# A change to a kernel

A Trainium2 kernel in raw Bass for eight cores. Each change is traced through the code before it is run; then its result is given, and at the end why.

## The inputs

From the reference program:

~~~python
D_MODEL = 1024
BATCH = 1
SEQ = 1024
DEPTH = 1
HEAD_DIM = 64
NSA_HEADS = 8
NSA_KV = 2
SWA_HEADS = 8
SWA_KV = 2
SWA_WINDOW = 128
NSA_CMP_LEN = 32
NSA_CMP_STRIDE = 16
NSA_CMP_HIDDEN = 4 * HEAD_DIM
NSA_SEL_LEN = 64
NSA_TOP_N = 16
NSA_WINDOW = 512
BLOCK_Q = 128
SEL_Q_BLOCK = 64
D_FF = 4 * D_MODEL
LN_EPS = 1e-5
NEG_INF = -1e30
FORCE_SCORE = 1e9
NSA_Q = NSA_HEADS * HEAD_DIM
NSA_KVW = NSA_KV * HEAD_DIM
SWA_Q = SWA_HEADS * HEAD_DIM
SWA_KVW = SWA_KV * HEAD_DIM
IN_SIZES = (NSA_Q, NSA_KVW, NSA_KVW, NSA_KVW, NSA_KVW, NSA_KVW, NSA_KVW, 3 * NSA_HEADS, SWA_Q, SWA_KVW, SWA_KVW, D_MODEL, D_MODEL)
IN_COLS = sum(IN_SIZES)
kernel_name = "nsa_swa_sink_hybrid_deepnorm"
_drawn_inputs = setup_inputs
def setup_inputs(seed: int = 0) -> dict:
    key = jax.random.key(seed)
    ks = jax.random.split(key, 18)
    beta = (8.0 * DEPTH) ** -0.25
    def nrm(k, shape, scale):
        return jax.random.normal(k, shape, jnp.float32) * scale
    return {
        "x": nrm(ks[0], (BATCH, SEQ, D_MODEL), 1.0),
        "w_in": nrm(ks[1], (DEPTH, D_MODEL, IN_COLS), D_MODEL ** -0.5),
        "cmp_pos_k": nrm(ks[2], (DEPTH, NSA_CMP_LEN, HEAD_DIM), 0.02),
        "cmp_w1_k": nrm(ks[3], (DEPTH, NSA_CMP_LEN, HEAD_DIM, NSA_CMP_HIDDEN), (NSA_CMP_LEN * HEAD_DIM) ** -0.5),
        "cmp_w2_k": nrm(ks[4], (DEPTH, NSA_CMP_HIDDEN, HEAD_DIM), NSA_CMP_HIDDEN ** -0.5),
        "cmp_pos_v": nrm(ks[5], (DEPTH, NSA_CMP_LEN, HEAD_DIM), 0.02),
        "cmp_w1_v": nrm(ks[6], (DEPTH, NSA_CMP_LEN, HEAD_DIM, NSA_CMP_HIDDEN), (NSA_CMP_LEN * HEAD_DIM) ** -0.5),
        "cmp_w2_v": nrm(ks[7], (DEPTH, NSA_CMP_HIDDEN, HEAD_DIM), NSA_CMP_HIDDEN ** -0.5),
        "sink_logits": nrm(ks[8], (DEPTH, SWA_HEADS), 0.5),
        "w_branch_a": nrm(ks[9], (DEPTH, NSA_Q, D_MODEL), beta * NSA_Q ** -0.5),
        "w_branch_b": nrm(ks[10], (DEPTH, SWA_Q, D_MODEL), beta * SWA_Q ** -0.5),
        "w_out": nrm(ks[11], (DEPTH, D_MODEL, D_MODEL), beta * D_MODEL ** -0.5),
        "ln1_g": 1.0 + nrm(ks[12], (DEPTH, D_MODEL), 0.02),
        "ln1_b": nrm(ks[13], (DEPTH, D_MODEL), 0.02),
        "w_up": nrm(ks[14], (DEPTH, D_MODEL, D_FF), D_MODEL ** -0.5),
        "w_down": nrm(ks[15], (DEPTH, D_FF, D_MODEL), beta * D_FF ** -0.5),
        "ln2_g": 1.0 + nrm(ks[16], (DEPTH, D_MODEL), 0.02),
        "ln2_b": nrm(ks[17], (DEPTH, D_MODEL), 0.02),
    }
def setup_inputs(seed=0):
    import zlib
    import numpy as np
    out = dict(_drawn_inputs(seed))
    spreads = {}
    factors = {'cmp_pos_k': 8.0,
     'cmp_w1_k': 8.0,
     'cmp_w2_k': 7.933,
     'cmp_pos_v': 8.0,
     'cmp_w1_v': 3.642,
     'sink_logits': 8.0,
     'ln1_g': 2.774,
     'ln2_g': 8.172,
     'ln2_b': 8.219,
     'ln1_b': 6.667}
    for name, (base, spread) in spreads.items():
        noise = np.random.default_rng([zlib.crc32(name.encode()), seed]).standard_normal(out[name].shape)
        drawn = base * np.exp(spread * noise) if base else spread * noise
        out[name] = __import__('jax').numpy.asarray(drawn.astype(out[name].dtype))
    for name, factor in factors.items():
        out[name] = (out[name] * factor).astype(out[name].dtype)
    return out
~~~

## The kernel

This version passes the check below. Parts that the changes do not touch are left out, as marked.

~~~python
from contextlib import ExitStack
import numpy as np
import concourse.bass as bass
from concourse import mybir
F32 = mybir.dt.float32
F32R = mybir.dt.float32r
ALU = mybir.AluOpType
ACT = mybir.ActivationFunctionType
CORES = 8
P = 128
SEQ = 1024
D_MODEL = 1024
HEAD_DIM = 64
HEADS = 8
KV = 2
R = HEADS // KV
CMP_LEN = 32
CMP_STRIDE = 16
CMP_HIDDEN = 4 * HEAD_DIM
# ... lines 20 to 26 left out
HALF = 512
# ... lines 28 to 30 left out
CB = SEQ // CMP_STRIDE
CT = CMP_LEN * HEAD_DIM // P
# ... lines 33 to 41 left out
QUARTERS = [slice(q, q + QUARTER) for q in range(0, D_MODEL, QUARTER)]
# ... lines 43 to 60 left out
UNITS = ([(f"kv{i}", 2, 2 * P) for i in range(KT // 2)] + [("kb", KT, P)]
# ... lines 62 to 69 left out
U = {name: n for n, (name, _, _) in enumerate(UNITS)}
# ... lines 71 to 80 left out
    slots, before, uses, holder, count = [], [], [], {}, {}
# ... lines 82 to 97 left out
HI_SLOT, HI_BEFORE, _ = ring(HI_RING)
def attention_units():
    units, seg, block = [], 0, 0
    for kind, g in (("swa", 0), ("swa", 1), ("slc", 0), ("wc", 0), ("slc", 1), ("wc", 1)):
# ... lines 102 to 117 left out
OUT_BANK, GATE_BANK = 6, 7
PIECE_UNITS = [n for n, (name, _, _) in enumerate(UNITS) if name.startswith(("cmp_w1", "gate"))]
PIECES = 4 * len(PIECE_UNITS)
HIDDEN_PIECES = 4 * 4
# ... lines 122 to 128 left out
def attention_order():
    keys = [sum(n for _, _, n, _ in u["row"]) for u, _ in PARTS]
    work = {"project_kw": [6.4], "project_ks": [5.2] * 2,
            "scores": [0.08 * (len(u["row"]) - 1) + 2 * (n + 64 * (len(u["row"]) - 1)) / 2400 for (u, _), n in zip(PARTS, keys)], "maxima": [0.1 * len(u["row"]) + n / 960 for (u, _), n in zip(PARTS, keys)],
            "exp": [0.28 * len(u["row"]) + n / 1200 for (u, _), n in zip(PARTS, keys)], "sums": [0.07] * len(PARTS),
            "scale": [0.18 * len(u["row"]) + n / 1000 for (u, _), n in zip(PARTS, keys)],
            "turn": [0.43] * BLOCKS, "high": [0.48] * BLOCKS, "low": [0.6] * BLOCKS, "weigh": [0.43] * BLOCKS,
# ... lines 136 to 150 stand in the diff
    eager = {"split_high": -0.3, "split_low": -0.3, "pool_low": -0.3, "piece": -0.1, "branch_b": -0.1, "branch_a": -0.1,
             "project_kw": -0.2, "project_ks": -0.2}
    engine_of = {kind: engine for engine, kinds in engines.items() for kind in kinds}
# ... lines 154 to 165 left out
        for kind, parts in (("split_low", LOW_BY_VECTOR), ("pool_low", BESIDE_BY_POOL)):
            need[kind] = sum(part <= (n, half) for part in parts)
        return need
    def needs(kind, n):
        if kind in ("scores", "maxima", "exp", "sums", "scale"):
# ... lines 171 to 176 left out
        if kind in ("turn", "high", "low", "weigh"):
            u, i = ALL_BLOCKS[n]
            return {"turn": {"scale": u["part0"] + R, "low": n - 1, "cmp_low": 1, "ks_low": 2 * KV if n else 0},
                    "high": {"turn": n + 1, "weigh": n + 1 - PT_RING},
                    "low": {"high": n + 1},
                    "weigh": {"low": n + 1, "ks_low": 4 * KV, "out": u["step"] if u["opens"] and i == 0 else 0}}[kind]
        gate = n - HIDDEN_PIECES
        return {"project_kw": lambda: {"piece": HIDDEN_PIECES, **split(U["kw"], 1)},
                "project_ks": lambda: {"project_kw": 1, **split(U["ks"], 1)},
                "out_part": lambda: {"weigh": STEP_END[n] + 1, "out": n}, "out": lambda: {"out_part": n + 1},
                "o_high": lambda: {"out": n + 1}, "o_low": lambda: {"o_high": n + 1},
# ... lines 188 to 197 stand in the diff
                "exp_table": lambda: {"gelu_tanh": 1}, "sigmoid": lambda: {"exp": len(PARTS), "gate_out": 2 * (n + 1)},
                "gate_out": lambda: {"piece": HIDDEN_PIECES + KT * (n + 1), "compress": 1},
                "split_high": lambda: unit_end(HI_BEFORE[BESIDE[n][0]], HI_SLOT[BESIDE[n][0]]),
                "split_low": lambda: {"split_high": BESIDE.index(LOW_BY_VECTOR[n]) + 1},
                "pool_low": lambda: {"split_high": BESIDE.index(BESIDE_BY_POOL[n]) + 1},
                "branch_b": lambda: {"piece": PIECES, "maxima": len(PARTS), "o_low": n % (HEADS // 2) // 2 + 1,
# ... lines 204 to 217 left out
        _, _, engine, kind, n, start = min(ready)
# ... lines 219 to 225 left out
def layer(nc, x_t, x_own, key_token, query_token, weights, cmp_w2, cmp_pos, sinks, ln, out):
    ctx = ExitStack()
    base = 16512
    def sb(name, at, shape, dt=F32):
        return nc.alloc_sbuf_tensor_at(name, shape, dt, offset=base + int(at * 1024))
    def sem(name):
        return ctx.enter_context(nc.semaphore(name))
    ident = sb("ident", 0, [P, P])
# ... lines 234 to 239 left out
    pos_t = sb("pos_t", 0.75, [P, 2, CT])
# ... lines 241 to 275 left out
    TURNED_TOKENS = P * VALUE_KINDS.count(1)
    V_SLOT = [KV * sum(VALUE_KINDS[:b]) for b in range(KB + 1)]
    v_all = sb("v_all", 169, [P, V_SLOT[KB], 2 * HEAD_DIM], F32R)
# ... lines 279 to 294 stand in the diff
    q_st = {m: sb(f"q_st_{m}", QUERIES_AT + 4 * i, [P, HEADS, P], F32R) for i, m in enumerate(MIXERS)}
    q_rows = sb("q_rows", 202, [P, 2, HALF])
    t_slc = sb("t_slc", 202, [P, SEQ])
    w2 = sb("w2", 206, [P, 2, 3 * HEAD_DIM])
# ... lines 299 to 310 left out
    ps = ctx.enter_context(nc.psum_tensor("ps", [P, 8, HALF], F32))
    def wide(bank):
        return ps[:, bank:bank + 2, :].rearrange("p a b -> p (a b)")
    KC_BANK, VC_BANK, KB_BANK, Q_BANK, HIDDEN_BANK = 0, 2, 4, (5, 6), 7
    QT_BANK = {"swa": 4, "nsa": 7}
    GT_BANK, CMP_BANK, KW_BANK, KS_BANK = 4, 4, 2, 5
    IDLE_BANK = 7
    VT_BANK = 0
    VALUES = [((3,), 5), ((4,), 6), ((0, 1, 2), 1), ((5,), 2), ((6,), 0), ((7,), 1)]
# ... lines 320 to 327 left out
    unit_done = sem("unit_done")
# ... lines 329 to 331 left out
    xl_ready = sem("xl_ready")
    own_copied = sem("own_copied")
# ... lines 334 to 340 stand in the diff
    query_in = sem("query_in")
    key_in = sem("key_in")
# ... lines 343 to 345 left out
    t_slc_ready = sem("t_slc_ready")
    t_swa_ready = sem("t_swa_ready")
# ... lines 348 to 356 stand in the diff
    k_hi_ready = {what: sem(f"k_hi_ready_{what}") for what in KEYS}
    k_lo_ready = {what: sem(f"k_lo_ready_{what}") for what in KEYS}
# ... lines 359 to 362 left out
    hidden_copied = sem("hidden_copied")
    gelu_step = sem("gelu_step")
# ... lines 365 to 371 stand in the diff
    vt_done = sem("vt_done")
    vt_copied = sem("vt_copied")
# ... lines 374 to 423 left out
    def unit(buffers, slots, n):
        _, tiles, cols = UNITS[n]
# ... lines 426 to 445 left out
    def keys_out(what, bank, rows):
        if what == "win":
            return ps[rows, bank:bank + 2, 0:WIN_KEYS // 2]
        return ps[rows, bank, 0:min(HALF, KEYS[what][2])]
    def keys_in(keys, what, rows, g, half):
        if what == "slc":
# ... lines 452 to 457 stand in the diff
    def value_slots(group):
        blocks, bank = VALUES[group]
        first, end = V_SLOT[blocks[0]], V_SLOT[blocks[-1] + 1]
        return slice(first, end), ps[:, bank, 0:(end - first) * HEAD_DIM].rearrange("p (n d) -> p n d", d=HEAD_DIM)
    cmp_values = ps[0:CB, CMP_BANK, P:3 * P].rearrange("p (g d) -> p g d", g=KV)[:, :, HEAD_DIM:P]
# ... lines 463 to 465 left out
    def _(sp):
        def load_unit(n):
            if RAW_BEFORE[n] is not None:
                sp.wait_ge(unit_done, RAW_BEFORE[n] + 1)
# ... lines 470 to 473 left out
            elif n > INPUT_READ:
                sp.wait_ge(unit_done, INPUT_READ + 1)
# ... lines 476 to 495 left out
    def _(pool):
        pool.dma_start(pos_t[:, :, :], cmp_pos).then_inc(pos_in, 16)
# ... lines 498 to 500 left out
        pool.memset(ident[:, :], 0.0).then_inc(ident_step, 1)
        pool.wait_ge(ident_step, 1)
# ... lines 503 to 528 stand in the diff
        pool.wait_ge(key_in, 16)
        pool.tensor_scalar(t_slc[:, :], t_slc[:, :], query[:, :], -1.0, ALU.subtract, ALU.mult).then_inc(distance_step, 1)
        pool.wait_ge(distance_step, 1)
        pool.affine_select(out=t_slc[:, :], in_=t_slc[:, :], pattern=[[-1, SEQ]], compare_op=ALU.is_ge,
# ... lines 533 to 539 left out
        pool.wait_ge(unit_done, U["cmp_w1_3"] + 1)
# ... lines 541 to 547 left out
        def scale(u, r):
            pool.wait_ge(scale_ready, u["part0"] + r + 1)
            for i, (what, _, keys, at) in enumerate(u["row"]):
# ... lines 551 to 553 left out
                pool.tensor_scalar(row, row, row_s[:, c:c + 1],
                                   1.0 if what == "swa" else gate[:, column:column + 1],
                                   ALU.mult, ALU.mult).then_inc(probs_ready, 1)
        def split_half(n, half):
            tiles = halves_of(n)[half]
            pool.wait_ge(w_hi_ready, 2 * n + half + 1)
            pool.tensor_tensor(lo_of(n)[:, tiles], unit(w_raw, RAW_SLOT, n)[:, tiles], hi_of(n)[:, tiles],
                               ALU.subtract).then_inc(w_lo_by_pool, 1)
        for kind, n in ORDER["pool"]:
# ... lines 563 to 570 left out
    def _(act):
# ... lines 572 to 574 left out
        def split_half(n, half):
            act.wait_ge(w_loaded[RAW_SLOT[n]], 16 * (RAW_USE[n] + 1))
            done_before = HI_RING[HI_SLOT[n]][3]
            if HI_BEFORE[n] is not None:
                act.wait_ge(unit_done, HI_BEFORE[n] + 1)
            elif done_before:
                act.wait_ge(unit_done, done_before)
            tiles = halves_of(n)[half]
            act.activation(hi_of(n)[:, tiles], unit(w_raw, RAW_SLOT, n)[:, tiles], ACT.Copy).then_inc(w_hi_ready, 1)
        def keys_high(what, bank, copies=range(2 * KV), half=0):
            for copy in copies:
                g, to = divmod(copy, 2)
                rows = slice(g * HEAD_DIM, (g + 1) * HEAD_DIM)
                act.activation(keys_in(k_hi, what, slice(to * HEAD_DIM, (to + 1) * HEAD_DIM), g, half),
                               keys_out(what, bank, rows), ACT.Copy).then_inc(k_hi_ready[what], 1)
        def queries_high(m):
            act.wait_ge(q_turned, MIXERS.index(m) + 1)
            for head in range(HEADS):
                rows = slice((head % 2) * HEAD_DIM, (head % 2 + 1) * HEAD_DIM)
                act.activation(q_st[m][rows, head, :], ps[rows, QT_BANK[m], (head // 2) * P:(head // 2 + 1) * P],
                               ACT.Copy, scale=query_scale(m, head)).then_inc(q_hi_ready, 1)
        def values_high(group):
            if group < len(VALUES) - 1:
                act.wait_ge(v_done, group + 1)
            else:
                act.wait_ge(unit_done, U["v1"] + 1)
# ... lines 601 to 609 stand in the diff
            act.wait_ge(x_loaded[part], 16)
            act.activation(xh[:, k, cols], x_raw[:, k, cols], ACT.Copy).then_inc(xh_ready, 1)
# ... lines 612 to 621 stand in the diff
        keys_high("swa", KB_BANK)
        split(U["v0"])
        act.wait_ge(unit_done, U["q1"] + 1)
        act.activation(q_rows[:, 0, :], ps[:, Q_BANK[0], :], ACT.Copy).then_inc(q_copied[0], 1)
        for name in ("v1", "cmp_w1_0"):
            split(U[name])
# ... lines 628 to 652 stand in the diff
                           ACT.Copy).then_inc(cmp_hi_ready, 1)
            act.activation(v_cmp[:, :, 0:HEAD_DIM], cmp_values, ACT.Copy).then_inc(cmp_hi_ready, 1)
        def exponentials(u, r):
            for s, (what, _, keys, at) in enumerate(u["row"]):
# ... lines 657 to 663 left out
        def turned_high(t, u, i):
            rows = CB if u["blocks"][i][0] == "cmp" else P
# ... lines 666 to 668 left out
            act.activation(pt_hi[t % PT_RING][0:rows, :, :],
                           ps[0:rows, T_BANKS[t % 2], :].rearrange("p (r q) -> p r q", r=R),
                           ACT.Copy).then_inc(pt_hi_ready, 1)
        def output_part(step):
# ... lines 673 to 675 left out
            act.activation(o_part[:, :, :], ps[HEAD_DIM:P, OUT_BANK, :].rearrange("p (r q) -> p r q", r=R),
                           ACT.Copy).then_inc(o_part_ready, 1)
        def output_high(step):
            u = CLOSING[STEP_END[step]]
            tiles = slice(2 * u["g"], 2 * u["g"] + 2)
            act.wait_ge(o_ready, 2 * (step + 1))
            act.activation(o_hi[u["mixer"]][:, tiles, :], o_raw[u["mixer"]][:, tiles, :], ACT.Copy).then_inc(o_hi_ready, 1)
        def gate_out(c):
            act.wait_ge(unit_done, U["gate0"] + 2 * c + 2)
            if c == 0:
                act.wait_ge(cmp_done, 1)
            act.activation(sig[:, c * HALF:(c + 1) * HALF], ps[:, GATE_BANK, :], ACT.Copy).then_inc(gate_copied, 1)
        for kind, n in ORDER["act"]:
# ... lines 689 to 698 left out
            elif kind == "ks_high":
# ... lines 700 to 702 left out
                else:
                    act.wait_ge(unit_done, U["ks"] + 1)
                keys_high("slc", KS_BANK + half, [copy], half)
            elif kind == "kw_high":
                act.wait_ge(unit_done, U["kw"] + 1)
# ... lines 708 to 711 left out
            elif kind == "sigmoid":
                act.wait_ge(gate_copied, 2 * n + 2)
                cols = slice(n * D_MODEL, (n + 1) * D_MODEL)
                act.activation(sig[:, cols], sig[:, cols], ACT.Sigmoid).then_inc(sig_ready, 1)
            elif kind == "hidden_out":
# ... lines 717 to 724 stand in the diff
                split_half(*BESIDE[n])
        split(U["out0"])
        split(U["out1"])
        act.wait_ge(exp_warm, 1)
        act.activation(warm[:, :], eps[:, :], ACT.Sqrt).then_inc(sqrt_warm, 1)
        for half in range(2):
            act.wait_ge(merged_turned, half + 1)
            act.activation(turned_hi[:, half * HT:(half + 1) * HT, :],
                           ps[:, MT_BANK + half, :].rearrange("p (t q) -> p t q", t=HT), ACT.Copy).then_inc(mt_hi_ready, 1)
# ... lines 734 to 740 left out
        for q in range(len(QUARTERS)):
            act.wait_ge(h_turned, q + 1)
            act.activation(turned_hi[:, q * QT:(q + 1) * QT, :],
                           ps[:, HT_BANK[q], 0:QUARTER].rearrange("p (t q) -> p t q", t=QT), ACT.Copy).then_inc(ht_hi_ready, 1)
            if q >= 2:
                split_half(U["up3"], q - 2)
        def relu_out(j):
            act.wait_ge(unit_done, U[f"up{2 * j + 1}"] + 1)
# ... lines 749 to 756 left out
        def hidden_high(j):
            act.wait_ge(u_turned, j + 1)
            if j >= 2:
                act.wait_ge(unit_done, U[f"down{2 * j - 3}"] + 1)
            act.activation(u_hi[j % 2][:, :, :], ps[:, UT_BANK[j % 2], :].rearrange("p (t q) -> p t q", t=HT),
                           ACT.Copy).then_inc(u_hi_ready, 1)
# ... lines 763 to 778 left out
    def _(dve):
# ... lines 780 to 783 left out
        def split_half(n, half):
            dve.wait_ge(w_hi_ready, 2 * n + half + 1)
            tiles = halves_of(n)[half]
            dve.tensor_tensor(lo_of(n)[:, tiles], unit(w_raw, RAW_SLOT, n)[:, tiles], hi_of(n)[:, tiles],
                              ALU.subtract).then_inc(w_lo_ready, 1)
        def keys_low(what, bank, copies=range(2 * KV), half=0):
            dve.wait_ge(k_hi_ready[what], 2 * KV * (half + 1))
            for copy in copies:
                g, to = divmod(copy, 2)
                rows = slice(g * HEAD_DIM, (g + 1) * HEAD_DIM)
                dve.tensor_tensor(keys_in(k_lo, what, slice(to * HEAD_DIM, (to + 1) * HEAD_DIM), g, half),
                                  keys_out(what, bank, rows), keys_in(k_hi, what, rows, g, half),
                                  ALU.subtract).then_inc(k_lo_ready[what], 1)
        def queries_low(m):
            dve.wait_ge(q_hi_ready, HEADS * (MIXERS.index(m) + 1))
            for head in range(HEADS):
                rows = slice((head % 2) * HEAD_DIM, (head % 2 + 1) * HEAD_DIM)
                other = slice((1 - head % 2) * HEAD_DIM, (2 - head % 2) * HEAD_DIM)
                dve.scalar_tensor_tensor(out=q_st[m][other, head, :],
                                         in0=ps[rows, QT_BANK[m], (head // 2) * P:(head // 2 + 1) * P],
                                         scalar=query_scale(m, head), in1=q_st[m][rows, head, :],
                                         op0=ALU.mult, op1=ALU.subtract).then_inc(q_lo_ready, 1)
        def values_low(group):
            dve.wait_ge(v_hi_ready, group + 1)
            slots, found = value_slots(group)
# ... lines 809 to 817 stand in the diff
                split(U["kv0"] + k // 2)
            dve.wait_ge(xh_ready, part + 1)
            dve.tensor_tensor(xl[:, k, cols], x_raw[:, k, cols], xh[:, k, cols], ALU.subtract).then_inc(xl_ready, 1)
        split(U["kb"])
        dve.wait_ge(sinks_in, 16)
        dve.tensor_scalar(sink_neg[:, :], sink_row[:, :], -1.0, None, ALU.mult).then_inc(sink_neg_ready, 1)
        dve.wait_ge(query_in, 16)
# ... lines 825 to 835 stand in the diff
        split(U["v1"])
        dve.wait_ge(unit_done, U["q3"] + 1)
# ... lines 838 to 848 stand in the diff
                          ALU.is_ge, ALU.mult).then_inc(absent_blocks, 1)
        dve.wait_ge(seen_ready, 1)
        dve.wait_ge(gate_ready, 1)
# ... lines 852 to 868 stand in the diff
                              k_hi["cmp"][:, :, :], ALU.subtract).then_inc(cmp_lo_ready, 1)
            dve.tensor_tensor(v_cmp[:, :, HEAD_DIM:2 * HEAD_DIM], cmp_values, v_cmp[:, :, 0:HEAD_DIM],
                              ALU.subtract).then_inc(cmp_lo_ready, 1)
        TABLE = {"swa": (t_swa, t_swa_ready), "slc": (t_slc, t_slc_ready), "win": (t_win, t_win_ready),
                 "cmp": (t_cmp, t_cmp_ready)}
        def maxima(u, r):
            if TURNED_BEFORE[u["number"]]:
                dve.wait_ge(probs_turned, TURNED_BEFORE[u["number"]])
            elif u["kind"] == "swa":
                dve.wait_ge(unit_done, U["cmp_w1_3"] + 1)
            else:
                dve.wait_ge(unit_done, INPUT_READ + 1)
            dve.wait_ge(scores_done, u["part0"] + r + 1)
            head = R * u["g"] + r
            for s, (what, _, keys, at) in enumerate(u["row"]):
# ... lines 884 to 888 left out
                dve.tensor_tensor_reduce(out=probs(u)[:, r, at:at + keys],
# ... lines 890 to 893 left out
                                         op0=ALU.add, op1=ALU.min, accum_out=m_neg[:, c:c + 1]).then_inc(row_max, 1)
# ... lines 895 to 899 left out
        def turned_low(t, u, i):
            rows = CB if u["blocks"][i][0] == "cmp" else P
            dve.wait_ge(pt_hi_ready, t + 1)
            dve.tensor_tensor(pt_lo[t % PT_RING][0:rows, :, :],
                              ps[0:rows, T_BANKS[t % 2], :].rearrange("p (r q) -> p r q", r=R),
                              pt_hi[t % PT_RING][0:rows, :, :], ALU.subtract).then_inc(pt_lo_ready, 1)
        def outputs(step):
            u = CLOSING[STEP_END[step]]
            dve.wait_ge(o_part_ready, u["step"] + 1)
            high = ps[0:HEAD_DIM, OUT_BANK, :].rearrange("p (a b q) -> p b a q", b=2, q=P)
            low = o_part[:, :, :].rearrange("p (a b) q -> p b a q", b=2)
            for odd in range(2):
                dve.tensor_tensor(o_raw[u["mixer"]][odd * HEAD_DIM:(odd + 1) * HEAD_DIM, 2 * u["g"]:2 * u["g"] + 2, :],
                                  high[:, odd], low[:, odd], ALU.add).then_inc(o_ready, 1)
        def output_low(step):
            u = CLOSING[STEP_END[step]]
            m, tiles = u["mixer"], slice(2 * u["g"], 2 * u["g"] + 2)
            dve.wait_ge(o_hi_ready, step + 1)
            dve.tensor_tensor(o_lo[m][:, tiles, :], o_raw[m][:, tiles, :], o_hi[m][:, tiles, :],
                              ALU.subtract).then_inc(o_lo_ready, 1)
        for kind, n in ORDER["dve"]:
# ... lines 921 to 943 left out
        def branch_done(side, half):
            if half == 0:
                dve.wait_ge(y_half_done, side + 1)
            else:
                dve.wait_ge(unit_done, U["branch0"] + 2 * side + 2)
        dve.wait_ge(sig_ready, 1)
        for half, cols in enumerate(halves):
            branch_done(0, half)
            dve.tensor_tensor(side_b[:, cols], sig[:, cols], ps[:, Y_BANK[0] + half, :], ALU.mult).then_inc(gated, 1)
        def merge(half):
# ... lines 954 to 956 left out
            dve.tensor_tensor(merged[:, cols], sig[:, D_MODEL + half * HALF:D_MODEL + (half + 1) * HALF],
                              ps[:, Y_BANK[1] + half, :], ALU.mult).then_inc(gated, 1)
            dve.wait_ge(gated, 2 + half + 1)
            dve.tensor_tensor(merged[:, cols], merged[:, cols], side_b[:, cols], ALU.add).then_inc(merged_ready, 1)
# ... lines 961 to 996 left out
        def shift(n, dst, cols, count):
            dve.wait_ge(rstd_ready, n + 1)
            dve.wait_ge(centred, count)
            dve.scalar_tensor_tensor(out=dst[:, cols], in0=dst[:, cols], scalar=rstd[:, n, 1:2],
                                     in1=ln_rows[:, 2 * n + 1, cols], op0=ALU.mult, op1=ALU.add).then_inc(shifted, 1)
        def normed_low(q):
            dve.wait_ge(ht_hi_ready, q + 1)
            dve.tensor_tensor(turned_lo[:, q * QT:(q + 1) * QT, :],
                              ps[:, HT_BANK[q], 0:QUARTER].rearrange("p (t q) -> p t q", t=QT),
                              turned_hi[:, q * QT:(q + 1) * QT, :], ALU.subtract).then_inc(ht_lo_ready, 1)
# ... lines 1007 to 1016 left out
        def hidden_low(j):
            dve.wait_ge(u_hi_ready, j + 1)
            dve.tensor_tensor(u_lo[j % 2][:, :, :], ps[:, UT_BANK[j % 2], :].rearrange("p (t q) -> p t q", t=HT),
                              u_hi[j % 2][:, :, :], ALU.subtract).then_inc(u_lo_ready, 1)
# ... lines 1021 to 1040 left out
    def _(pe):
# ... lines 1042 to 1060 left out
        for part, (k, cols) in enumerate(X_PARTS):
# ... lines 1062 to 1078 left out
            if t == 1:
                done.then_inc(unit_done, 1)
        project_keys(U["kb"], [ps[:, KB_BANK, 0:SWA_KEYS]], SWA0, SWA_KEYS).then_inc(unit_done, 1)
        for i in range(4):
# ... lines 1083 to 1088 left out
            done.then_inc(unit_done, 1)
        def turn_queries(m):
            side = MIXERS.index(m)
            pe.wait_ge(q_copied[side], 1)
            for j in range(HT):
# ... lines 1094 to 1100 stand in the diff
            done = product([ps[:, VT_BANK, 0:TURNED_TOKENS]], hi_of(n)[:, t, 0:P], lo_of(n)[:, t, 0:P],
                           [xh[:, k, 0:TURNED_TOKENS]], [xl[:, k, 0:TURNED_TOKENS]], k == 0, k == KT - 1)
        done.then_inc(vt_done, 1)
        for group, (blocks, bank) in enumerate(VALUES):
# ... lines 1105 to 1111 stand in the diff
                pe.wait_ge(vt_copied, 1)
                for b in blocks:
                    done = pe.transpose(ps[:, bank, b * P:(b + 1) * P], vt_rows[:, b * P:(b + 1) * P], ident[:, :])
# ... lines 1115 to 1120 left out
            for k in range(KT):
# ... lines 1122 to 1124 left out
                if b == KB - 1 and t == KT // 2 - 1:
                    done.then_inc(unit_done, 1)
# ... lines 1127 to 1131 left out
        def project_window_keys():
            pe.wait_ge(v_lo_ready, TURNED_GROUP + 2)
            project_keys(U["kw"], [ps[:, KW_BANK + half, 0:WIN_KEYS // 2] for half in range(2)], WIN0,
                         WIN_KEYS // 2).then_inc(unit_done, 1)
        def project_selected_keys(half):
# ... lines 1137 to 1151 stand in the diff
                for f in range(2):
                    done = pe.matmul(ps[0:CB, CMP_BANK, (1 + g) * P:(2 + g) * P], g_turned[:, 1, f, g * CB:(g + 1) * CB],
                                     w2[:, f, HEAD_DIM:3 * HEAD_DIM], start=f == 0, stop=f == 1)
# ... lines 1155 to 1184 left out
        def turn_probs(t, u, i):
            what, _, at = u["blocks"][i]
            rows = CB if what == "cmp" else P
# ... lines 1188 to 1197 left out
        def weigh_values(t):
            u, i = ALL_BLOCKS[t]
            rows = CB if u["blocks"][i][0] == "cmp" else P
# ... lines 1201 to 1211 left out
        def piece_of_unit(piece):
            n, quarter = PIECE_UNITS[piece // 4], piece % 4
            tiles = UNITS[n][1] // 4
            return n, range(quarter * tiles, (quarter + 1) * tiles)
        def hidden_piece(piece):
            n, tiles = piece_of_unit(piece)
            i = n - U["cmp_w1_0"]
# ... lines 1219 to 1225 stand in the diff
                done = product([ps[:, HIDDEN_BANK, kind * CMP_HIDDEN:(kind + 1) * CMP_HIDDEN]], cx_hi[kind][:, t, :],
                               cx_lo[kind][:, t, :], [hi_of(n)[:, tt, :]], [lo_of(n)[:, tt, :]], t == 0, t == CT - 1)
                if tt == UNITS[n][1] - 1:
                    done.then_inc(unit_done, 1)
        def gate_piece(piece):
            c, k = divmod(piece - HIDDEN_PIECES, KT)
            n, (t,) = piece_of_unit(piece)
            if c == 0 and k == 0:
                pe.wait_ge(hidden_copied, 1)
# ... lines 1235 to 1240 left out
            if t == KT // 2 - 1:
                done.then_inc(unit_done, 1)
        def branch_product(m, half, k):
# ... lines 1244 to 1252 left out
            if half == 1 and t == 1:
                done.then_inc(unit_done, 1)
            elif half == 0 and k == HEADS // 2 - 1:
                done.then_inc(y_half_done, 1)
        for kind, n in ORDER["pe"]:
# ... lines 1258 to 1282 left out
        def turn_merged(half):
# ... lines 1284 to 1286 left out
            for j in range(HT):
                at = half * HALF + j * P
# ... lines 1289 to 1304 left out
        def parts_apart(stat_hi, stat_lo, n0, first_k, last_k):
            for i in range(len(SUM_PARTS)):
                for k in range(first_k, last_k):
                    n, t = n0 + (k - first_k) // 2, (k - first_k) % 2
                    done = wide_product(k, (i,), stat_hi, stat_lo, n, t, False, k == last_k - 1)
                    if i == len(SUM_PARTS) - 1 and t == 1:
                        done.then_inc(unit_done, 1)
                if i < len(SUM_PARTS) - 1:
                    done.then_inc(sum_part_done, 1)
        for k in range(HT):
# ... lines 1315 to 1318 left out
            if t == 1:
                done.then_inc(unit_done, 1)
# ... lines 1321 to 1324 left out
        def turn_normed(q):
            pe.wait_ge(shifted, q + 1)
            for j in range(QT):
                at = QUARTERS[q].start + j * P
# ... lines 1329 to 1382 left out
def weight_units(w_in, cmp_w1_k, cmp_w1_v, w_branch_a, w_branch_b, w_out, w_up, w_down):
    def tiles(w, row0, count, col0, cols):
# ... lines 1385 to 1393 left out
    found = []
# ... lines 1395 to 1398 left out
        kind = name.rstrip("0123456789")
# ... lines 1400 to 1406 left out
        elif kind in ("out", "down"):
# ... lines 1408 to 1443 left out
~~~

## The check

Each version is built for the chip and then run in the instruction-level simulator with its race detector on. The run must end, and the outputs must be finite and agree with the reference within bounds. A version can fail by a data race, a semaphore race, a deadlock, NaN or inf, wrong values, a read of memory that it has not written, or a refusal by the build. The simulator fills memory that was never written with NaN and refuses most reads of bytes that still belong to an earlier tile. The race detector takes semaphore waits and drains, with what follows from them, as order. Queue order serves between TensorE's matmuls and transposes, except in the row-tile case below; on another engine it does not order a compute instruction's write after an earlier compute instruction's read, whatever the distance. It also counts as data races, when nothing orders them, two engines on one PSUM bank and 32-partition quadrant, reads included; two matmuls from different row tiles of one tiling mode into one bank and quadrant; and two Pool instructions in which different Q7 cores both read or both write the same 16 partitions, the cores being counted from each operand's start partition. A wait on an engine's compute instruction covers its earlier compute instructions. Most reads of SBUF or PSUM bytes last written under another tensor's name are refused, padding included.

## Change 1, to the kernel above

~~~diff
--- before.py
+++ after.py
@@ -136,15 +136,15 @@
             "out_part": [0.48] * len(STEP_END), "out": [0.7] * len(STEP_END),
             "o_high": [0.27] * len(STEP_END), "o_low": [0.34] * len(STEP_END),
             "ks_high": [0.48] * 4 * KV, "ks_low": [0.6] * 4 * KV, "kw_high": [1.3], "kw_low": [1.6],
-            "hidden_out": [0.48], "gelu_cube": [1.7], "gelu_tanh": [0.5], "gelu_end": [1.1], "gelu_turn": [0.43], "exp_table": [1.4], "sigmoid": [2.3, 0.95],
-            "gelu_turned": [0.48], "compress": [0.9], "cmp_high": [0.32], "cmp_low": [0.4],
+            "hidden_out": [0.48], "gelu_cube": [2.6], "gelu_tanh": [0.5], "gelu_end": [1.1], "gelu_turn": [0.43], "exp_table": [1.4], "sigmoid": [2.3, 0.95],
+            "compress": [0.9], "cmp_high": [0.32], "cmp_low": [0.4],
             "piece": [0.64] * PIECES, "gate_out": [0.48] * 4,
             "split_high": [UNITS[n][1] * UNITS[n][2] / 2150 for n, _ in BESIDE],
             "split_low": [UNITS[n][1] * UNITS[n][2] / 1800 for n, _ in LOW_BY_VECTOR],
             "pool_low": [UNITS[n][1] * UNITS[n][2] / 890 for n, _ in BESIDE_BY_POOL],
             "branch_b": [0.64] * HEADS, "branch_a": [0.64] * FIRST_A}
     engines = {"pe": ("project_kw", "project_ks", "gelu_turn", "compress", "turn", "weigh", "scores", "piece", "branch_b", "branch_a"),
-               "act": ("out_part", "o_high", "hidden_out", "gelu_tanh", "gelu_turned", "cmp_high", "ks_high", "kw_high",
+               "act": ("out_part", "o_high", "hidden_out", "gelu_tanh", "cmp_high", "ks_high", "kw_high",
                        "high", "exp", "gate_out", "exp_table", "sigmoid", "split_high"),
                "dve": ("out", "o_low", "gelu_cube", "gelu_end", "cmp_low", "kw_low", "low", "sums", "maxima", "ks_low",
                        "split_low"), "pool": ("scale", "pool_low")}
@@ -188,10 +188,9 @@
                 "ks_high": lambda: {"project_ks": n // (2 * KV) + 1},
                 "ks_low": lambda: {"ks_high": 2 * KV * (n // (2 * KV) + 1)},
                 "kw_high": lambda: {"project_kw": 1}, "kw_low": lambda: {"kw_high": 1},
-                "hidden_out": lambda: {"piece": HIDDEN_PIECES}, "gelu_cube": lambda: {"hidden_out": 1},
+                "hidden_out": lambda: {"piece": HIDDEN_PIECES}, "gelu_turn": lambda: {"hidden_out": 1}, "gelu_cube": lambda: {"gelu_turn": 1},
                 "gelu_tanh": lambda: {"gelu_cube": 1}, "gelu_end": lambda: {"gelu_tanh": 1},
-                "gelu_turn": lambda: {"gelu_end": 1}, "gelu_turned": lambda: {"gelu_turn": 1},
-                "compress": lambda: {"gelu_turned": 1}, "cmp_high": lambda: {"compress": 1},
+                "compress": lambda: {"gelu_end": 1}, "cmp_high": lambda: {"compress": 1},
                 "cmp_low": lambda: {"cmp_high": 1},
                 "piece": lambda: {"project_ks": 2 * (gate >= 0), **split(PIECE_UNITS[n // 4], n % 4 // 2),
                                   "hidden_out": gate >= 0, "gate_out": max(0, gate) // KT},
@@ -279,16 +278,15 @@
     k_hi["cmp"] = sb("k_hi_cmp", 184, [P, KV, CB], F32R)
     k_lo["cmp"] = sb("k_lo_cmp", 184.5, [P, KV, CB], F32R)
     v_cmp = sb("v_cmp", 185, [CB, KV, 2 * HEAD_DIM], F32R)
-    kcs = [sb(f"kcs{i}", 147 + 4 * i, [P, SEQ]) for i in range(2 * KV)]
-    cx_raw = [sb(f"cx_raw{i}", 131 + 8 * i, [P, CT, KV * CB]) for i in range(2)]
     cx_lo = [sb(f"cx_lo{i}", 131 + 8 * i, [P, CT, KV * CB], F32R) for i in range(2)]
     cx_hi = [sb(f"cx_hi{i}", 147 + 8 * i, [P, CT, KV * CB], F32R) for i in range(2)]
     vt_rows = sb("vt_rows", 163, [P, TURNED_TOKENS])
-    g_in = sb("g_in", 157, [P, 2 * CMP_HIDDEN])
-    g_t = sb("g_t", 159, [P, 2 * CMP_HIDDEN])
-    g_u = sb("g_u", 161, [P, 2 * CMP_HIDDEN])
-    g_out = sb("g_out", 163, [P, 2 * CMP_HIDDEN])
+    g_rows = sb("g_rows", 157, [P, 2 * CMP_HIDDEN])
+    g_in = sb("g_in", 159, [P, 2 * CMP_HIDDEN])
+    g_t = sb("g_t", 161, [P, 2 * CMP_HIDDEN])
+    g_u = sb("g_u", 163, [P, 2 * CMP_HIDDEN])
     g_turned = sb("g_turned", 157, [P, 2, 2, P])
+    pos_row = sb("pos_row", 1.6328125, [P, 4, KV])
     sig = sb("sig", 157, [P, 2 * D_MODEL])
     xoh = sb("xoh", 186, [P, KT, P], F32R)
     xol = sb("xol", 190, [P, KT, P], F32R)
@@ -334,7 +332,6 @@
     ident_step = sem("ident_step")
     ident_ready = sem("ident_ready")
     eps_ready = sem("eps_ready")
-    edge_ready = sem("edge_ready")
     pos_in = sem("pos_in")
     w2_in = sem("w2_in")
     sinks_in = sem("sinks_in")
@@ -348,9 +345,8 @@
     t_win_ready = sem("t_win_ready")
     absent_blocks = sem("absent_blocks")
     t_cmp_ready = sem("t_cmp_ready")
-    kc_staged = sem("kc_staged")
-    vc_staged = sem("vc_staged")
-    cx_ready = sem("cx_ready")
+    pos_hi_ready = sem("pos_hi_ready")
+    pos_placed = sem("pos_placed")
     cx_hi_ready = sem("cx_hi_ready")
     cx_lo_ready = sem("cx_lo_ready")
     selected_half_done = sem("selected_half_done")
@@ -365,7 +361,6 @@
     tanh_done = sem("tanh_done")
     gelu_ready = sem("gelu_ready")
     g_turn_done = sem("g_turn_done")
-    g_turned_ready = sem("g_turned_ready")
     cmp_done = sem("cmp_done")
     cmp_hi_ready = sem("cmp_hi_ready")
     cmp_lo_ready = sem("cmp_lo_ready")
@@ -452,6 +447,17 @@
             return keys[what][rows, g, half, :]
         part = keys[what][rows, g, :]
         return part.rearrange("p (a b) -> p a b", a=2) if what == "win" else part
+    def block_tokens(kind, g, parity):
+        rows = wide((KC_BANK, VC_BANK)[kind])[g * HEAD_DIM:(g + 1) * HEAD_DIM, :]
+        two = rows.rearrange("p (c t two) -> p two t c", t=CT // 2, two=2)
+        return [two[:, parity, :, late:late + CB - 1] for late in range(2)]
+    def block_tiles(cx, g, parity):
+        rows = cx[parity * HEAD_DIM:(parity + 1) * HEAD_DIM, :, g * CB:(g + 1) * CB - 1]
+        return [rows[:, late * CT // 2:(late + 1) * CT // 2, :] for late in range(2)]
+    def pos_places(cx):
+        return cx[:, :, :].rearrange("p t (g c) -> p t g c", g=KV)[:, :, :, CB - 1]
+    def pos_values(kind):
+        return pos_t[:, kind, :].unsqueeze(2).to_broadcast([P, CT, KV])
     def halves_of(n):
         tiles = UNITS[n][1]
         return slice(0, tiles // 2), slice(tiles // 2, tiles)
@@ -503,26 +509,9 @@
         pool.affine_select(out=ident[:, :], in_=ident[:, :], pattern=[[-1, P]], compare_op=ALU.not_equal,
                            fill=1.0, base=0, channel_multiplier=1).then_inc(ident_ready, 1)
         pool.memset(eps[:, :], LN_EPS).then_inc(eps_ready, 1)
-        for kind in range(2):
-            blocks = cx_raw[kind][:, :, :].rearrange("p t (g c) -> p t g c", g=KV)
-            pool.memset(blocks[:, :, :, CB - 1:CB], 0.0).then_inc(edge_ready, 1)
         pool.wait_ge(xl_ready, len(X_PARTS))
         pool.tensor_copy(xoh[:, :, :], xh[:, :, OWN:SEQ]).then_inc(own_copied, 1)
         pool.tensor_copy(xol[:, :, :], xl[:, :, OWN:SEQ]).then_inc(own_copied, 1)
-        pool.wait_ge(pos_in, 16)
-        for kind in range(2):
-            if kind == 0:
-                pool.wait_ge(kc_staged, 2 * KV)
-            else:
-                pool.wait_ge(vc_staged, 2 * KV)
-            for g in range(KV):
-                seq = kcs[KV * kind + g][:, :].rearrange("p (c t two) -> p two t c", t=CT // 2, two=2)
-                for late in range(2):
-                    tiles = slice(late * CT // 2, (late + 1) * CT // 2)
-                    pool.tensor_tensor(cx_raw[kind][:, tiles, g * CB:(g + 1) * CB - 1],
-                                       seq[:, 0, :, late:late + CB - 1],
-                                       pos_t[:, kind, tiles].unsqueeze(2).to_broadcast([P, CT // 2, CB - 1]),
-                                       ALU.add).then_inc(cx_ready, 1)
         pool.wait_ge(q_turned, 2)
         pool.dma_start(t_slc[:, :], key_token.partition_broadcast(P)).then_inc(key_in, 16)
         pool.wait_ge(query_in, 16)
@@ -601,9 +590,14 @@
             slots, found = value_slots(group)
             act.activation(v_all[:, slots, 0:HEAD_DIM], found, ACT.Copy).then_inc(v_hi_ready, 1)
         def blocks_high(kind):
-            act.wait_ge(edge_ready, kind + 1)
-            act.wait_ge(cx_ready, 4 * KV)
-            act.activation(cx_hi[kind][:, :, :], cx_raw[kind][:, :, :], ACT.Copy).then_inc(cx_hi_ready, 1)
+            for g in range(KV):
+                for parity in range(2):
+                    for to, found in zip(block_tiles(cx_hi[kind], g, parity), block_tokens(kind, g, parity)):
+                        act.activation(to, found, ACT.Copy).then_inc(cx_hi_ready, 1)
+        def positions_high():
+            act.wait_ge(pos_in, 16)
+            for kind in range(2):
+                act.activation(pos_places(cx_hi[kind]), pos_values(kind), ACT.Copy).then_inc(pos_hi_ready, 1)
         for part, (k, cols) in enumerate(X_PARTS):
             if part == 0 or (k % 2 == 0 and k > 0):
                 split(U["kv0"] + k // 2)
@@ -612,10 +606,7 @@
         for name in ("kb", "q0", "q1"):
             split(U[name])
         act.wait_ge(unit_done, U["kb"])
-        for g in range(KV):
-            rows = slice(g * HEAD_DIM, (g + 1) * HEAD_DIM)
-            act.activation(kcs[g][0:HEAD_DIM, :], wide(KC_BANK)[rows, :], ACT.Copy).then_inc(kc_staged, 1)
-            act.activation(kcs[g][HEAD_DIM:P, 0:SEQ - 1], wide(KC_BANK)[rows, 1:SEQ], ACT.Copy).then_inc(kc_staged, 1)
+        blocks_high(0)
         for name in ("q2", "q3"):
             split(U[name])
         act.wait_ge(unit_done, U["kb"] + 1)
@@ -628,25 +619,21 @@
         act.wait_ge(vt_done, 1)
         act.activation(vt_rows[:, :], ps[:, VT_BANK, 0:TURNED_TOKENS], ACT.Copy).then_inc(vt_copied, 1)
         queries_high("swa")
+        blocks_high(1)
+        positions_high()
         for group in range(len(VALUES)):
             if group == 3:
                 queries_high("nsa")
-            if group in (1, 4):
-                blocks_high(group // 4)
             if group == len(VALUES) - 1:
                 act.wait_ge(unit_done, U["v1"] + 1)
                 act.activation(gate[:, :], ps[:, VALUES[group][1], 3 * KVW:VALUE_COLS], ACT.Sigmoid).then_inc(gate_ready, 1)
             values_high(group)
         def hidden_out():
             act.wait_ge(unit_done, U["cmp_w1_3"] + 1)
-            act.activation(g_in[:, :], ps[:, HIDDEN_BANK, :], ACT.Copy).then_inc(hidden_copied, 1)
+            act.activation(g_rows[:, :], ps[:, HIDDEN_BANK, :], ACT.Copy).then_inc(hidden_copied, 1)
         def gelu_tanh():
-            act.wait_ge(gelu_step, 3)
+            act.wait_ge(gelu_step, 5)
             act.activation(g_u[:, :], g_t[:, :], ACT.Tanh, scale=float(GELU_IN)).then_inc(tanh_done, 1)
-        def gelu_turned():
-            act.wait_ge(g_turn_done, 1)
-            act.activation(g_turned[:, :, :, :], ps[:, GT_BANK, :].rearrange("p (a b c) -> p a b c", a=2, b=2),
-                           ACT.Copy).then_inc(g_turned_ready, 1)
         def compressed_high():
             act.wait_ge(cmp_done, 1)
             act.activation(k_hi["cmp"][:, :, :], ps[:, CMP_BANK, 0:KV * CB].rearrange("p (g c) -> p g c", g=KV),
@@ -717,8 +704,6 @@
                 hidden_out()
             elif kind == "gelu_tanh":
                 gelu_tanh()
-            elif kind == "gelu_turned":
-                gelu_turned()
             elif kind == "cmp_high":
                 compressed_high()
             else:
@@ -809,9 +794,19 @@
             dve.tensor_tensor(v_all[:, slots, HEAD_DIM:2 * HEAD_DIM], found, v_all[:, slots, 0:HEAD_DIM],
                               ALU.subtract).then_inc(v_lo_ready, 1)
         def blocks_low(kind):
-            dve.wait_ge(cx_hi_ready, kind + 1)
-            dve.tensor_tensor(cx_lo[kind][:, :, :], cx_raw[kind][:, :, :], cx_hi[kind][:, :, :],
-                              ALU.subtract).then_inc(cx_lo_ready, 1)
+            done = 4 * KV * kind
+            for g in range(KV):
+                for parity in range(2):
+                    for to, found, high in zip(block_tiles(cx_lo[kind], g, parity), block_tokens(kind, g, parity),
+                                               block_tiles(cx_hi[kind], g, parity)):
+                        done += 1
+                        dve.wait_ge(cx_hi_ready, done)
+                        dve.tensor_tensor(to, found, high, ALU.subtract).then_inc(cx_lo_ready, 1)
+        def positions_low():
+            for kind in range(2):
+                dve.wait_ge(pos_hi_ready, kind + 1)
+                dve.tensor_tensor(pos_places(cx_lo[kind]), pos_values(kind), pos_places(cx_hi[kind]),
+                                  ALU.subtract).then_inc(pos_placed, 1)
         dve.memset(idle[:, :], 0.0).then_inc(idle_ready, 1)
         for part, (k, cols) in enumerate(X_PARTS):
             if part == 0 or (k % 2 == 0 and k > 0):
@@ -825,11 +820,7 @@
         dve.tensor_scalar(seen[:, :], query[:, :], float(CMP_LEN - 1), None, ALU.is_ge).then_inc(seen_ready, 1)
         for name in ("q0", "q1"):
             split(U[name])
-        dve.wait_ge(unit_done, U["kb"])
-        for g in range(KV):
-            rows = slice(g * HEAD_DIM, (g + 1) * HEAD_DIM)
-            dve.tensor_copy(kcs[KV + g][0:HEAD_DIM, :], wide(VC_BANK)[rows, :]).then_inc(vc_staged, 1)
-            dve.tensor_copy(kcs[KV + g][HEAD_DIM:P, 0:SEQ - 1], wide(VC_BANK)[rows, 1:SEQ]).then_inc(vc_staged, 1)
+        blocks_low(0)
         for name in ("q2", "q3", "v0"):
             split(U[name])
         keys_low("swa", KB_BANK)
@@ -838,11 +829,11 @@
         dve.tensor_copy(q_rows[:, 1, :], ps[:, Q_BANK[1], :]).then_inc(q_copied[1], 1)
         split(U["cmp_w1_0"])
         queries_low("swa")
+        blocks_low(1)
+        positions_low()
         for group in range(len(VALUES)):
             if group == 3:
                 queries_low("nsa")
-            if group in (1, 4):
-                blocks_low(group // 4)
             values_low(group)
         dve.wait_ge(t_slc_ready, 1)
         dve.tensor_scalar(t_cmp[:, :], t_slc[:, :].rearrange("p (c t) -> p c t", t=CMP_STRIDE)[:, :, 0], MASKED / 2, MASKED,
@@ -852,17 +843,24 @@
         cmp_gates = gate[:, :].rearrange("p (h b) -> p h b", b=BRANCHES)[:, :, 0]
         dve.tensor_scalar(cmp_gates, cmp_gates, seen[:, :], None, ALU.mult).then_inc(gate_fixed, 1)
         def gelu_cube():
-            dve.wait_ge(hidden_copied, 1)
+            dve.wait_ge(g_turn_done, 1)
+            turned = ps[:, GT_BANK, :].rearrange("p (f g c) -> p f g c", f=4, g=KV)
+            dve.tensor_copy(pos_row[:, :, :], turned[:, :, :, CB - 1]).then_inc(gelu_step, 1)
+            dve.wait_ge(gelu_step, 1)
+            dve.tensor_tensor(g_in[:, :].rearrange("p (f g c) -> p f g c", f=4, g=KV), turned,
+                              pos_row[:, :, :].unsqueeze(3).to_broadcast([P, 4, KV, CB]), ALU.add).then_inc(gelu_step, 1)
+            dve.wait_ge(gelu_step, 2)
             dve.tensor_tensor(g_t[:, :], g_in[:, :], g_in[:, :], ALU.mult).then_inc(gelu_step, 1)
-            dve.wait_ge(gelu_step, 1)
+            dve.wait_ge(gelu_step, 3)
             dve.tensor_scalar(g_t[:, :], g_t[:, :], 0.044715, 1.0, ALU.mult, ALU.add).then_inc(gelu_step, 1)
-            dve.wait_ge(gelu_step, 2)
+            dve.wait_ge(gelu_step, 4)
             dve.tensor_tensor(g_t[:, :], g_t[:, :], g_in[:, :], ALU.mult).then_inc(gelu_step, 1)
         def gelu_end():
             dve.wait_ge(tanh_done, 1)
             dve.tensor_scalar(g_u[:, :], g_u[:, :], 1.0, 0.5, ALU.add, ALU.mult).then_inc(gelu_step, 1)
-            dve.wait_ge(gelu_step, 4)
-            dve.tensor_tensor(g_out[:, :], g_u[:, :], g_in[:, :], ALU.mult).then_inc(gelu_ready, 1)
+            dve.wait_ge(gelu_step, 6)
+            dve.tensor_tensor(g_turned[:, :, :, :].rearrange("p a b c -> p (a b c)"), g_u[:, :], g_in[:, :],
+                              ALU.mult).then_inc(gelu_ready, 1)
         def compressed_low():
             dve.wait_ge(cmp_hi_ready, 2)
             dve.tensor_tensor(k_lo["cmp"][:, :, :], ps[:, CMP_BANK, 0:KV * CB].rearrange("p (g c) -> p g c", g=KV),
@@ -1094,7 +1092,7 @@
                 done = pe.transpose(ps[:, QT_BANK[m], j * P:(j + 1) * P], q_rows[:, side, j * P:(j + 1) * P], ident[:, :])
             done.then_inc(q_turned, 1)
         pe.wait_ge(ident_ready, 1)
-        pe.wait_ge(kc_staged, 2 * KV)
+        pe.wait_ge(cx_lo_ready, 4 * KV)
         for k in range(KT):
             n, t = U["v0"] + k // (KT // 2), k % (KT // 2)
             weights_ready(n, t)
@@ -1105,7 +1103,7 @@
             if group < 2:
                 pe.wait_ge(q_copied[group], 1)
             elif group == TURNED_GROUP + 1:
-                pe.wait_ge(vc_staged, 2 * KV)
+                pe.wait_ge(cx_lo_ready, 2 * 4 * KV)
             elif group == TURNED_GROUP + 3:
                 pe.wait_ge(v_lo_ready, TURNED_GROUP + 1)
             if group == TURNED_GROUP:
@@ -1137,15 +1135,15 @@
             done = project_keys(U["ks"], [ps[:, KS_BANK + half, :]], half * HALF, HALF)
             done.then_inc(unit_done if half else selected_half_done, 1)
         def turn_gelu():
-            pe.wait_ge(gelu_ready, 1)
+            pe.wait_ge(hidden_copied, 1)
             for kind in range(2):
                 for f in range(2):
                     at = (2 * kind + f) * P
-                    done = pe.transpose(ps[:, GT_BANK, at:at + P], g_out[:, at:at + P], ident[:, :])
+                    done = pe.transpose(ps[:, GT_BANK, at:at + P], g_rows[:, at:at + P], ident[:, :])
             done.then_inc(g_turn_done, 1)
         def compress():
             pe.wait_ge(w2_in, 16)
-            pe.wait_ge(g_turned_ready, 1)
+            pe.wait_ge(gelu_ready, 1)
             for f in range(2):
                 pe.matmul(ps[:, CMP_BANK, 0:KV * CB], w2[:, f, 0:2 * HEAD_DIM], g_turned[:, 0, f, :], start=f == 0, stop=f == 1)
             for g in range(KV):
@@ -1219,7 +1217,8 @@
             kind = i // 2
             if piece == 0:
                 pe.wait_ge(q_lo_ready, 2 * HEADS)
-            pe.wait_ge(cx_lo_ready, kind + 1)
+            pe.wait_ge(cx_lo_ready, 4 * KV * (kind + 1))
+            pe.wait_ge(pos_placed, kind + 1)
             for tt in tiles:
                 weights_ready(n, tt)
                 t = (i % 2) * CT // 2 + tt
~~~

### Trace

1. Hunks in diff order.
 - Cost table, engine list, `needs`: `gelu_turned` goes, `gelu_turn` follows `hidden_out`, `gelu_cube` follows `gelu_turn`.
 - SBUF: `kcs`, `cx_raw`, `g_out` go; `g_rows` 157, `g_in` 159, `g_t` 161, `g_u` 163, `g_turned` 157, `pos_row` 1.6328125.
 - Semaphores: `edge_ready`, `kc_staged`, `vc_staged`, `cx_ready`, `g_turned_ready` go; `pos_hi_ready`, `pos_placed` come.
 - Helpers: `block_tokens`, `block_tiles`, `pos_places`, `pos_values`.
 - Pool: edge memsets and the addition of positions go.
 - ACT: `blocks_high` reads PSUM banks 0-3 straight into `cx_hi`; `positions_high` is new; `hidden_out` writes `g_rows`; `gelu_tanh` waits for 5.
 - DVE: the body of `blocks_low` is new and so is `positions_low`; staging goes; `gelu_cube` and `gelu_end` work on the turned layout.
 - PE: waits become `cx_lo_ready` 8 and 16; `turn_gelu` reads `g_rows`; `compress` waits on `gelu_ready`; `hidden_piece` waits for 8 or 16 and for `pos_placed`.

2. Indices. CT = 32*64/128 = 16 and CB = 64. `block_tokens` splits 1024 tokens as c=64, t=8, two=2, so an element is token 16c+2t+parity, plus 16 when late=1. The result is [64, 8, 63]. `block_tiles` gives tiles 0:8 or 8:16 and columns g*64 to g*64+62, also [64, 8, 63]. Tile 8*late+t on half `parity` holds block position 2*(8*late+t)+parity, which is what the old `kcs` staging produced. The shapes and the mapping agree.

3. Positions. `pos_places` is [P, 16, 2] at columns 63 and 127, and `pos_values` broadcasts to [P, 16, 2]. With the eight block writes per kind, every column of `cx_hi` and `cx_lo` is written under its own name. The hidden row of block 63 then becomes pos @ w1. `turned` is [P, 4, 2, 64], and adding its column 63 to all columns gives (tokens+pos) @ w1 by linearity. Block 63 itself now gets twice the position term instead of zero. Is it ever attended? Its last token would be 16*63+31 = 1039, beyond the 1023 available, so causality excludes it. The lines that complete `t_cmp` are left out, but a finite key in place of a zero key is harmless under any causal mask.

4. Counts. Each kind makes 2*2*2 = 8 increments of `cx_hi_ready` and of `cx_lo_ready`. `blocks_low(0)` waits for 1..8 and `blocks_low(1)` for 9..16. PE waits for 4*KV = 8 before writing `VT_BANK` 0 and for 16 before group 3 writes bank 2. Each of these covers all reads of the pair being overwritten. `gelu_step` runs 1, 2 (addition), 3, 4, 5, then 6 in `gelu_end`; the waits 1, 2, 3, 4, 5, 6 match.

5. First trips of `blocks_high(0)` against `blocks_low(0)`. ACT waits for `unit_done` at `U["kb"]`, then issues without any further wait:
 - item 1: g=0, parity=0, late=0, input partitions 0-63, tokens 0..1006, banks 0 and 1;
 - item 2: g=0, parity=0, late=1, partitions 0-63, tokens 16 to 1022, banks 0 and 1;
 - items 3 and 4: parity 1, the same partitions and banks;
 - items 5 to 8: g=1, partitions 64-127, banks 0 and 1.
 DVE does `done += 1`, `dve.wait_ge(cx_hi_ready, done)`, then a `tensor_tensor` whose `found` is the same PSUM view. With done=1 it may start once ACT item 1 has completed, and it reads partitions 0-63 of banks 0 and 1.

6. Does anything hold ACT items 2 to 4 apart from DVE item 1? ACT's `blocks_high` has no wait on `cx_lo_ready`. DVE's wait for 1 covers only item 1. Before it, DVE runs `split(U["q1"])`, whose `w_hi_ready` comes from ACT work issued before `blocks_high(0)`. Nothing orders the two. Two engines therefore access quadrants 0 and 1 of banks 0 and 1 together. The Trainium skill's PSUM page says that ACT and VectorE on one bank and quadrant collide, reads against reads included, and the check counts that as a data race.

7. Middle and last trips. DVE item 4 (wait 4) is unordered with nothing in g=0, since ACT item 4 is complete, and ACT items 5 to 8 lie in other quadrants. DVE item 5 (wait 5) reads partitions 64-127 against ACT items 6 to 8, the same collision. DVE item 8 has all of ACT's done. Kind 1 repeats it on banks 2 and 3: the wait for 9 against ACT items 10 to 12. By contrast `keys_low` waits for `2 * KV * (half + 1)`, `queries_low` for all `HEADS`, and the old staging gave ACT banks 0-1 and DVE banks 2-3.

8. Operands. `blocks_low` has one PSUM and one SBUF tensor input. Output and `high` start on the same partition, and the second PSUM input limit is kept. ACT moves between partition halves as `keys_high` already does.

9. Reuse. `g_rows` (157-159) lies over `cx_hi1` and is written after `unit_done` of `cmp_w1_3`, behind PE's waits on `cx_lo_ready` 16 and `pos_placed` 2. `g_turned` overwrites it only after DVE waited for `g_turn_done`. `g_in` and `g_t` are behind the same wait. `sig` chunk 0 waits for `cmp_done`, which follows `gelu_ready`. `g_u` at 163 lies over `vt_rows`, whose transposes precede `g_turn_done`. `pos_row` takes bytes 1672 to 1703; its neighbours are left out.

10. Progress. ACT's `blocks_high(1)` needs only finished VC banks. DVE follows it, and PE group 3 follows DVE. `positions_high` needs only `pos_in`. No cycle appears.

11. Weighing. The arithmetic, counts and reuse close. What remains is that ACT and DVE read banks 0-1, and later 2-3, on the same quadrants with one-item handshakes. It is unordered on every schedule and comes early in the run, so a data race by PSUM bank conflict is forecast.

Verdict before the run: it fails with a data race (chance of passing: 4 in 100).

### Result

The version was refused by the build.

~~~text
AssertionError: SBUF tensor pos_row_143 offset=18184 not aligned to 32
  line 1439, in kernel: layer(nc, aps["x_t"], aps["x_own"], aps["key_token"], aps["query_token"],
  line 289, in layer: pos_row = sb("pos_row", 1.6328125, [P, 4, KV])
  line 229, in sb: return nc.alloc_sbuf_tensor_at(name, shape, dt, offset=base + int(at * 1024))
~~~

## Trying a fix

The message gives `pos_row` the offset 18184. `sb` adds `base` 16512 to int(1.6328125 * 1024) = 1672, and 18184 = 568 * 32 + 8, so the change's new `pos_row` line misses the 32-byte rule. The other new tiles stand at whole KiB, which are multiples of 32 from a base that is one. A repair must supply an aligned place for 32 bytes that are free. The neighbours near 1672 are left out, so offset 161 is the safer choice: `pos_row` is last read by the addition, and `g_t` is written there only after `dve.wait_ge(gelu_step, 2)`. Behind the refusal stands the bank conflict of steps 5 to 7. It is mended too, by letting `blocks_low` wait for all eight `cx_hi_ready` counts of its kind.

~~~diff
--- before.py
+++ after.py
@@ -287,5 +287,5 @@
     g_u = sb("g_u", 163, [P, 2 * CMP_HIDDEN])
     g_turned = sb("g_turned", 157, [P, 2, 2, P])
-    pos_row = sb("pos_row", 1.6328125, [P, 4, KV])
+    pos_row = sb("pos_row", 161, [P, 4, KV])
     sig = sb("sig", 157, [P, 2 * D_MODEL])
     xoh = sb("xoh", 186, [P, KT, P], F32R)
@@ -795,11 +795,9 @@
                               ALU.subtract).then_inc(v_lo_ready, 1)
         def blocks_low(kind):
-            done = 4 * KV * kind
+            dve.wait_ge(cx_hi_ready, 4 * KV * (kind + 1))
             for g in range(KV):
                 for parity in range(2):
                     for to, found, high in zip(block_tiles(cx_lo[kind], g, parity), block_tokens(kind, g, parity),
                                                block_tiles(cx_hi[kind], g, parity)):
-                        done += 1
-                        dve.wait_ge(cx_hi_ready, done)
                         dve.tensor_tensor(to, found, high, ALU.subtract).then_inc(cx_lo_ready, 1)
         def positions_low():
~~~

Offset 161 gives 181376 = 5668 * 32. The first write of `pos_row` follows `g_turn_done`, hence every TensorE read of `cx_hi1`. The waits for 8 and 16 leave ACT finished on each bank pair before DVE reads it, and ACT waits for nothing from `blocks_low`, so no cycle arises. Remaining risks are the PSUM and SBUF inputs of `blocks_low` on different partition halves, the earlier use of bank 4, and the left-out mask of block 63. Chance of passing: 76 in 100.

The patched version passed the check.

The pass confirms that the build accepts the new offset and that both hunks together suffice in the check; it was not run on a chip. The wait was not tested alone, so its need is not proven. It orders more than needed: 4 counts per g would let DVE read g=0 during ACT's g=1. "ACT waits for nothing from `blocks_low`" is false: `act.wait_ge(vt_done, 1)` follows PE's wait on `cx_lo_ready`, though still without a cycle.

## Why change 1 failed

The builder requires a multiple of 32 for the offset of an SBUF tensor placed as `sb` places it here, and the message itself names the 32. It is stricter than the Trainium skill's SBUF page, which asks only for a start at a multiple of the element size, a rule that F32 data meets here. Before the change `pos_row` did not exist, and the tiles that the change removes all stood at whole KiB.

On a chip. The build refuses this version, so no program exists and nothing reaches a chip.

The trace in hindsight. The forecast was wrong. Step 9 computed `pos_row` as bytes 1672 to 1703 and stopped at overlap: "its neighbours are left out". It never added `base` or tested the start against a granule, and step 8 checked operands and engines but not the allocation. The offsets of the other tiles that the change adds or moves are whole KiB.

Step 11 ranked a fault of the run first, although a build refusal is always met before it. The overlap in steps 5 to 7 is sound by the check's bank rule, but the failing version was never run, so no result shows it. The patched version does not have it, because `blocks_low` waits for 8 and then 16. The recounted numbers in steps 2 to 4 hold. Step 10 says that `blocks_high(1)` "needs only finished VC banks", which leaves out `act.wait_ge(vt_done, 1)` ahead of it in ACT's queue. Its conclusion that no cycle appears still holds.

To carry over. When a change adds or moves a raw SBUF tensor at a hand-picked offset, add the base, convert to bytes and check that the result is a multiple of 32 before tracing any run-time order.
